# A change to a kernel

A Trainium2 kernel in Tile for eight cores. Each change is traced through the code before it is run; then its result is given, and at the end why.

## The inputs

From the reference program:

~~~python
D_MODEL = 1024
BATCH = 1
SEQ = 512
DEPTH = 2
D_FF = 2816
LRU_WIDTH = 1024
LRU_HEADS = 4
LRU_HEAD_DIM = LRU_WIDTH // LRU_HEADS
LRU_CONV = 4
LRU_PAD = (2, 1)
LRU_C = 8.0
SC_WIDTH = 512
SC_CONV = 3
SC_PAD = (1, 1)
SGU_WIDTH = 512
SGU_HEADS = 4
SGU_HEAD_DIM = SGU_WIDTH // SGU_HEADS
CHUNK = 128
N_BRANCH = 3
EPS = 1e-6
_PART = (LRU_WIDTH, LRU_WIDTH, SC_WIDTH, SC_WIDTH, SC_WIDTH,
         SGU_WIDTH, SGU_WIDTH, N_BRANCH * D_MODEL)
D_IN = sum(_PART)
SPLIT_POINTS = tuple(int(p) for p in np.cumsum(_PART)[:-1])
kernel_name = "hybrid_rglru_shortconv_sgu_encoder"
_first_inputs = setup_float32
_narrow_inputs = setup_float32
~~~

The reference program's inputs, by name, type and shape, before any split over the cores:

~~~text
x: bfloat16 [1, 512, 1024]
ffn1_pre_g: bfloat16 [2, 1024]
ffn1_w_gate: bfloat16 [2, 1024, 2816]
ffn1_w_up: bfloat16 [2, 1024, 2816]
ffn1_w_down: bfloat16 [2, 2816, 1024]
ffn1_post_g: bfloat16 [2, 1024]
mix_pre_g: bfloat16 [2, 1024]
w_in: bfloat16 [2, 1024, 7680]
lru_conv_w: bfloat16 [2, 4, 1024]
lru_conv_b: bfloat16 [2, 1024]
lru_wa: bfloat16 [2, 2, 4, 256, 256]
lru_ba: bfloat16 [2, 2, 1024]
lru_wx: bfloat16 [2, 2, 4, 256, 256]
lru_bx: bfloat16 [2, 2, 1024]
lru_lambda: bfloat16 [2, 2, 1024]
lru_w_out: bfloat16 [2, 1024, 1024]
sc_conv_w: bfloat16 [2, 3, 512]
sc_w_out: bfloat16 [2, 512, 1024]
sgu_ln_g: bfloat16 [2, 512]
sgu_ln_b: bfloat16 [2, 512]
sgu_w_s: bfloat16 [2, 4, 128, 128]
sgu_b: bfloat16 [2, 4, 128]
sgu_w_out: bfloat16 [2, 512, 1024]
w_o: bfloat16 [2, 1024, 1024]
mix_post_g: bfloat16 [2, 1024]
ffn2_pre_g: bfloat16 [2, 1024]
ffn2_w_gate: bfloat16 [2, 1024, 2816]
ffn2_w_up: bfloat16 [2, 1024, 2816]
ffn2_w_down: bfloat16 [2, 2816, 1024]
ffn2_post_g: bfloat16 [2, 1024]
~~~

## The kernel

This version passes the check below. Lines that stand in the diff are not repeated here, as marked.

~~~python
from concourse import mybir
import concourse.bass as bass
from concourse.masks import make_identity
FP = mybir.dt.float32
BF = mybir.dt.bfloat16
I32 = mybir.dt.int32
A = mybir.AluOpType
AF = mybir.ActivationFunctionType
AX = mybir.AxisListType.X
CORES = ("core_a", "core_b", "hbm")
GROUPS = [list(range(8))]
L, D, F, S = 2, 1024, 2816, 512
FS = F // 8
# ... lines 14 to 20 stand in the diff
        "ffn1_w_up": (None, None, CORES),
        "ffn1_w_down": (None, CORES, None),
        "ffn2_w_gate": (None, None, CORES),
        "ffn2_w_up": (None, None, CORES),
        "ffn2_w_down": (None, CORES, None),
        "lru_wa": (None, None, ("core_a", "core_b"), None, "hbm"),
        "lru_wx": (None, None, ("core_a", "core_b"), None, "hbm"),
        "lru_ba": (None, None, CORES),
        "lru_bx": (None, None, CORES),
        "lru_lambda": (None, None, CORES),
        "lru_w_out": (None, None, CORES),
        "sc_conv_w": (None, None, CORES),
        "sc_w_out": (None, None, CORES),
        "sgu_ln_g": (None, CORES),
        "sgu_ln_b": (None, CORES),
        "sgu_w_s": (None, ("core_a", "core_b"), None, None),
        "sgu_b": (None, ("core_a", "core_b"), None),
        "sgu_w_out": (None, None, CORES),
        "w_o": (None, CORES, None),
    }
def kernel(tc, ins, outs):
    nc = tc.nc
    V, SC, PE, GP, SY = nc.vector, nc.scalar, nc.tensor, nc.gpsimd, nc.sync
    pid = SY.partition_id()
    out = outs[0]
    with (
        tc.sbuf_pool(name="const", bufs=1) as cst,
        tc.sbuf_pool(name="wts", bufs=2) as wp,
        tc.sbuf_pool(name="act", bufs=1) as ap,
        tc.sbuf_pool(name="tmp", bufs=2) as tp,
        tc.psum_pool(name="ps", bufs=7) as ps,
        tc.psum_pool(name="pss", bufs=1) as pss,
    ):
        def bank(dt=FP, n=512):
            return ps.tile([128, n], dt, name="bank", tag="bank")
        pending = []
        meter = [0]
        def load(*args, **kw):
            pending.append((args, kw))
        def release(after=None):
            args, kw = pending.pop(0)
            d = SY.dma_start(*args, **kw)
            if after is not None:
                tc.add_manual_dep(d.ins, after.ins.name, mybir.DependencyInfo(mybir.DependencyClass.Sync, mybir.DependencyReason.DATA),
                                  reason="weight loads keep pace with the matmuls")
        def need(*tiles):
            names = {t[:].tensor.name for t in tiles}
            last = max((i for i, (a, kw) in enumerate(pending) if kw["out"].tensor.name in names), default=-1)
            for _ in range(last + 1):
                release()
        def flush():
            while pending:
                release()
        def pace(inst, columns):
            meter[0] += columns
            while meter[0] >= PACE:
                meter[0] -= PACE
                if pending:
                    release(inst)
        def group(dst, pairs):
            n = len(pairs)
            for i, (lhsT, rhs) in enumerate(pairs):
                inst = PE.matmul(dst, lhsT=lhsT, rhs=rhs, start=i == 0, stop=i == n - 1)
            cols = 1
            for d in dst.shape[1:]:
                cols *= d
            pace(inst, cols * n)
        x_in = []
        for c in range(NCH):
            t = ap.tile([128, D], BF, name=f"xin{c}", tag=f"recv{c}")
            x_in.append(t)
        def load_x(c):
            load(out=x_in[c][:], in_=ins["x"][0, c * CH:(c + 1) * CH, :])
        ident = cst.tile([128, 128], BF, name="ident")
        make_identity(nc, ident[:])
        ones = cst.tile([128, 128], BF, name="ones")
# ... lines 97 to 117 stand in the diff
            wd = wp.tile([128, 3, D], BF, name="wd", tag="wd")
            for w, n in ((wg, "gate"), (wu, "up")):
                GP.memset(w[:, :, FS:384], 0.0)
                src = ins[f"{which}_w_{n}"][l].rearrange("(p k) f -> p k f", p=128)
                for h in range(2):
                    load(out=w[:, 4 * h:4 * h + 4, 0:FS], in_=src[:, 4 * h:4 * h + 4, :])
            GP.memset(wd[96:128, 2, :], 0.0)
            src = ins[f"{which}_w_down"][l]
            for j in range(2):
                load(out=wd[:, j, :], in_=src[j * 128:(j + 1) * 128, :])
            load(out=wd[0:96, 2, :], in_=src[256:352, :])
            return wg, wu, wd
        OWN, OTH = pid * 128, (pid // 2) * 256 + (1 - pid % 2) * 128
        small = {}
        def load_small():
            with nc.allow_non_contiguous_dma(reason="small per-channel parameters"):
                t = cst.tile([128, L, 4, 2], BF, name="convw")
                for l in range(L):
                    for j, off in ((0, OWN), (1, OTH)):
                        SY.dma_start(out=t[:, l, :, j], in_=ins["lru_conv_w"][l][:, bass.ds(off, 128)].rearrange("k c -> c k"))
                small["convw"] = t
                t = cst.tile([128, L, 2], BF, name="convb")
                for j, off in ((0, OWN), (1, OTH)):
                    SY.dma_start(out=t[:, :, j], in_=ins["lru_conv_b"][:, bass.ds(off, 128)].rearrange("l c -> c l"))
                small["convb"] = t
                for n in ("lru_ba", "lru_bx", "lru_lambda"):
                    t = cst.tile([128, L, 2], BF, name=n)
                    SC.dma_start(out=t[:], in_=ins[n][:, :, :].rearrange("l r c -> c l r"))
                    small[n] = t
                t = cst.tile([128, L, 3], BF, name="scw")
                V.memset(t[:], 0.0)
                SC.dma_start(out=t[0:64], in_=ins["sc_conv_w"][:, :, :].rearrange("l k c -> c l k"))
                small["scw"] = t
            for n in ("sgu_ln_g", "sgu_ln_b"):
                t = cst.tile([128, L, 64], BF, name=n)
                SC.dma_start(out=t[:], in_=ins[n][:, :].partition_broadcast(128))
                small[n] = t
            t = cst.tile([128, L, 128], BF, name="wsr")
            SC.dma_start(out=t[:], in_=ins["sgu_w_s"][:, 0].rearrange("l p q -> p l q"))
            wst = cst.tile([128, L, 128], BF, name="wst")
            for l in range(L):
                pt = bank(BF, 128)
# ... lines 160 to 165 stand in the diff
            hb = cst.tile([128, 2, L, 2], FP, name="hb")
            V.tensor_scalar(out=hb[:, 0], in0=small["lru_ba"][:], scalar1=0.5, scalar2=None, op0=A.mult)
            V.tensor_scalar(out=hb[:, 1], in0=small["lru_bx"][:], scalar1=0.5, scalar2=None, op0=A.mult)
            small["hb"] = hb
            hc = cst.tile([128, 2, L, 2], FP, name="hc")
            sp = cst.tile([128, L, 2], FP, name="sp")
            SC.activation(sp[:], small["lru_lambda"][:], AF.Softplus, scale=-1.0)
            V.tensor_scalar(out=hc[:, 0], in0=sp[:], scalar1=4.0, scalar2=None, op0=A.mult)
            V.tensor_scalar(out=hc[:, 1], in0=sp[:], scalar1=-4.0, scalar2=None, op0=A.mult)
            small["hc"] = hc
            cb = cst.tile([128, L, 2], FP, name="cb")
            V.tensor_copy(out=cb[:], in_=small["convb"][:])
            small["cb"] = cb
            for l in range(L):
                dg = cst.tile([128, 2, 4, 128], BF, name=f"diag{l}")
                for j in range(2):
                    for k in range(4):
                        V.tensor_scalar(out=dg[:, j, k, :], in0=ident[:], scalar1=small["convw"][:, l, k, j:j + 1],
                                        scalar2=None, op0=A.mult)
                small[f"diag{l}"] = dg
                ds = cst.tile([128, 3, 128], BF, name=f"sdiag{l}")
                for k in range(3):
                    V.tensor_scalar(out=ds[:, k, :], in0=ident[:], scalar1=small["scw"][:, l, k:k + 1],
                                    scalar2=None, op0=A.mult)
                small[f"sdiag{l}"] = ds
        def mix_weights(l):
            src = ins["w_in"][l].rearrange("(p k) c -> p k c", p=128)
            w = {}
            def cols(name, parts):
                t = wp.tile([128, 8, 128], BF, name=name, tag=name)
                o = 0
                for off, n in parts:
                    for k in range(0, 8, 512 // n):
                        load(out=t[:, k:k + 512 // n, o:o + n], in_=src[:, k:k + 512 // n, bass.ds(off, n)])
                    o += n
                w[name] = t
            cols("wx0", [(OWN + 1024, 128)])
            cols("wx1", [(OTH + 1024, 128)])
            cols("wP", [(pid * 64 + 2048, 64), (pid * 64 + 3584, 64)])
            cols("wQ", [(pid * 64 + 2560, 64), (pid * 64 + 4096, 64)])
            cols("wR", [(pid * 64 + 3072, 128)])
            cols("wG", [(OWN, 128)])
            t = wp.tile([128, 2, 2, 2, 128], BF, name="wrx", tag="wrx")
            for i, n in enumerate(("lru_wa", "lru_wx")):
                for r in range(2):
                    for kk, off in ((0, (pid % 2) * 128), (1, (1 - pid % 2) * 128)):
                        load(out=t[:, i, r, kk, :], in_=ins[n][l, r, 0][bass.ds(off, 128), :])
            w["wrx"] = t
            for b in range(3):
                cols(f"wm{b}", [(OWN + 4608 + b * 1024, 128)])
            t = wp.tile([128, 8, 128], BF, name="wla", tag="wla")
            for h in range(2):
                load(out=t[:, 4 * h:4 * h + 4, :], in_=ins["lru_w_out"][l][h * 512:(h + 1) * 512].rearrange("(r p) d -> p r d", p=128))
            w["wla"] = t
            t = wp.tile([128, 8, 128], BF, name="wbc", tag="wbc")
            load(out=t[0:64], in_=ins["sc_w_out"][l].rearrange("(r p) d -> p r d", p=64))
            load(out=t[64:128], in_=ins["sgu_w_out"][l].rearrange("(r p) d -> p r d", p=64))
            w["wbc"] = t
            t = wp.tile([128, D], BF, name="wo", tag="wo")
            load(out=t[:], in_=ins["w_o"][l])
            w["wo"] = t
            return w
# ... lines 228 to 239 stand in the diff
        def exchange(kind, dst, src, stream, **kw):
            with tc.collective(replica_groups=GROUPS, shared_outs=[dst], sems=1, stream=stream) as cc:
                (recv,) = cc.sems
                n = cc.remote_dma_broadcast_einops(dst, src, remote_sem=recv, **kw)
                cc.wait_inc(recv, n, acquire=[dst])
        def mean_sq(v, tag):
# ... lines 246 to 298 stand in the diff
            pg, pu = bank(), bank()
            for p, wt in ((pg, wg), (pu, wu)):
                need(wt)
                for j in range(3):
                    group(p[:, j * CH:(j + 1) * CH], [(wt[:, k, j * 128:(j + 1) * 128], xn[:, :, k, :]) for k in range(8)])
            sg = tp.tile([128, 3 * CH], BF, name="silu", tag="silu")
            SC.activation(sg[:], pg[:, 0:3 * CH], AF.Silu)
            h = tp.tile([128, 3, CH], BF, name="hT", tag="hT")
            V.tensor_tensor(out=h[:].rearrange("p j t -> p (j t)"), in0=pu[:, 0:3 * CH], in1=sg[:], op=A.mult)
            acc = (bank(), bank())
            need(wd)
            for dt in range(8):
# ... lines 311 to 446 stand in the diff
        for c in range(1, NCH):
            pending.insert(2 + 2 * c, ((), dict(out=x_in[c][:], in_=ins["x"][0, c * CH:(c + 1) * CH, :])))
        flush()
        xn = []
        ss = cst.tile([128, NCH], FP, name="ss")
        for c in range(NCH):
            junk = tp.tile([128, D], BF, name="junkx", tag="at")
            SC.activation(junk[:], x_in[c][:], AF.Square, accum_out=ss[:, c:c + 1])
            V.tensor_scalar(out=ss[:, c:c + 1], in0=ss[:, c:c + 1], scalar1=1.0 / D, scalar2=EPS, op0=A.mult, op1=A.add)
            rs = rsqrt(ss[:, c:c + 1], 1, "x")
            xs = tp.tile([128, D], BF, name="xs", tag="tt")
            V.tensor_scalar(out=xs[:], in0=x_in[c][:], scalar1=rs[:], scalar2=None, op0=A.mult)
            pt = bank(BF, 1024)
            for k in range(8):
                PE.transpose(pt[:, k * 128:(k + 1) * 128], xs[:].rearrange("t (m k) -> t k m", k=8)[:, k, :], ident[:])
# ... lines 462 to 468 stand in the diff
                    SC.activation(dst, src, AF.Identity, scale=g)
            xn.append(every)
        def own_tokens():
            xown = ap.tile([NCH * T, D], BF, name="xown", tag="xc")
            for c in range(NCH):
                SY.dma_start(out=xown[c * T:(c + 1) * T, :], in_=ins["x"][0, bass.ds(pid * T + c * CH, T), :])
            pT = bank(BF, 1024)
            for k in range(8):
                PE.transpose(pT[:, k * 64:(k + 1) * 64], xown[:].rearrange("t (m k) -> t k m", k=8)[:, k, :], ident[0:64, 0:64])
            for c in range(NCH):
# ... lines 479 to 507 stand in the diff
~~~

## The check

Each version is built for the chip and then run in the instruction-level simulator with its race detector on. The run must end, and the outputs must be finite and agree with the reference within bounds. A version can fail by a data race, a semaphore race, a deadlock, NaN or inf, wrong values, a read of memory that it has not written, or a refusal by the build. The simulator fills memory that was never written with NaN and refuses most reads of bytes that still belong to an earlier tile. Tile gives a tile its slot at its first write; tiles of one tag take their slots in the order in which the code first writes them, while other ready work may be reordered; a deadlock over slots is found when the kernel is built.

## Change 1, to the kernel above

~~~diff
--- before.py
+++ after.py
@@ -14,7 +14,9 @@
 NCH, CH = 4, 128
 T = CH // 8
 EPS = 1e-6
+RS_MAGIC, RS_A, RS_B, RS_C = 1597300000.0, -3.255914072501267, 4.765339421607826, 0.39848988
 PACE = 2200
+EPS_HI = 135 * 2.0**-27
 def input_shard_spec():
     return {
         "ffn1_w_gate": (None, None, CORES),
@@ -97,21 +99,17 @@
         V.memset(ones[:], 1.0 / D)
         one_row = cst.tile([1, 128], BF, name="one_row")
         V.memset(one_row[:], 1.0)
+        eps_row = cst.tile([1, 2, 128], BF, name="eps_row")
+        V.memset(eps_row[:, 0, :], EPS_HI)
+        V.memset(eps_row[:, 1, :], EPS - EPS_HI)
         gains = {}
-        for n, mul in (("ffn1_pre_g", 1.0), ("ffn1_post_g", 0.5), ("mix_pre_g", 1.0), ("mix_post_g", 1.0),
-                       ("ffn2_pre_g", 1.0), ("ffn2_post_g", 0.5)):
+        for n, mul in (("ffn1_pre_g", RS_C), ("ffn1_post_g", 0.5 * RS_C), ("mix_pre_g", RS_C), ("mix_post_g", RS_C),
+                       ("ffn2_pre_g", RS_C), ("ffn2_post_g", 0.5 * RS_C)):
             raw = cst.tile([128, L, 8], BF, name=n + "_b")
             SC.dma_start(out=raw[:], in_=ins[n][:, :].rearrange("l (p k) -> p l k", p=128))
-            if mul != 1.0:
-                g = cst.tile([128, L, 8], FP, name=n)
-                V.tensor_scalar(out=g[:], in0=raw[:], scalar1=mul, scalar2=None, op0=A.mult)
-                raw = g
-            gains[n] = raw
-            if n == "ffn1_pre_g":
-                gain_f = {}
-                g = cst.tile([128, L, 8], FP, name=n + "_f")
-                V.tensor_copy(out=g[:], in_=raw[:])
-                gain_f[n] = g
+            g = cst.tile([128, L, 8], FP, name=n)
+            V.tensor_scalar(out=g[:], in0=raw[:], scalar1=mul, scalar2=None, op0=A.mult)
+            gains[n] = g
         def ffn_weights(l, which):
             wg = wp.tile([128, 8, 384], BF, name="wg", tag="wg")
             wu = wp.tile([128, 8, 384], BF, name="wu", tag="wu")
@@ -160,6 +158,9 @@
                 PE.transpose(pt[:], t[:, l, :], ident[:])
                 V.tensor_copy(out=wst[:, l, :], in_=pt[:])
             small["wst"] = wst
+            t = cst.tile([128, L, 64], FP, name="ln_g")
+            V.tensor_scalar(out=t[:], in0=small["sgu_ln_g"][:], scalar1=RS_C, scalar2=None, op0=A.mult)
+            small["ln_g"] = t
             t = cst.tile([1, L, 128], BF, name="sgub")
             SC.dma_start(out=t[:], in_=ins["sgu_b"][:, :, :].rearrange("l o p -> o l p"))
             small["sgub"] = t
@@ -228,12 +229,12 @@
         def rsqrt(x, n, tag):
             y = tp.tile([128, n], FP, name="rs_y", tag=f"rs_y{tag}")
             t = tp.tile([128, n], FP, name="rs_t", tag=f"rs_t{tag}")
-            V.tensor_scalar(out=y[:].bitcast(I32), in0=x.bitcast(I32), scalar1=-0.5, scalar2=1597463007.0,
-                            op0=A.mult, op1=A.add)
-            for _ in range(2):
-                V.scalar_tensor_tensor(out=t[:], in0=y[:], scalar=-0.5, in1=y[:], op0=A.mult, op1=A.mult)
-                V.tensor_tensor(out=t[:], in0=t[:], in1=x, op=A.mult)
-                V.scalar_tensor_tensor(out=y[:], in0=t[:], scalar=1.5, in1=y[:], op0=A.add, op1=A.mult)
+            p = tp.tile([128, n], FP, name="rs_p", tag=f"rs_p{tag}")
+            V.tensor_scalar(out=y[:].bitcast(I32), in0=x.bitcast(I32), scalar1=-0.5, scalar2=RS_MAGIC, op0=A.mult, op1=A.add)
+            V.tensor_tensor(out=t[:], in0=y[:], in1=y[:], op=A.mult)
+            V.tensor_tensor(out=t[:], in0=t[:], in1=x, op=A.mult)
+            V.scalar_tensor_tensor(out=p[:], in0=t[:], scalar=RS_A, in1=t[:], op0=A.add, op1=A.mult)
+            V.scalar_tensor_tensor(out=y[:], in0=p[:], scalar=RS_B, in1=y[:], op0=A.add, op1=A.mult)
             return y
         def bcast_tok(g):
             return g.unsqueeze(2).to_broadcast([128, 8, T])
@@ -246,53 +247,64 @@
             sq = tp.tile([128, 8, T], BF, name="sq", tag="sq" + tag)
             SC.activation(sq[:], v, AF.Square)
             ms = pss.tile([128, T], FP, name="ms", tag="ms")
+            for i in range(2):
+                PE.matmul(ms[:], lhsT=eps_row[:, i, :], rhs=one_row[:, 0:T], start=i == 0, stop=False)
             for k in range(8):
-                PE.matmul(ms[:], lhsT=ones[:], rhs=sq[:, k, :], start=k == 0, stop=k == 7)
-            xs = tp.tile([128, T], FP, name="msx", tag="msx" + tag)
-            V.tensor_scalar(out=xs[:], in0=ms[:], scalar1=EPS, scalar2=None, op0=A.add)
-            return rsqrt(xs[:], T, tag)
+                PE.matmul(ms[:], lhsT=ones[:], rhs=sq[:, k, :], start=False, stop=k == 7)
+            return rsqrt(ms[:], T, tag)
         xT = [None] * NCH
-        def spread(c, acc, scale):
+        def spread(c, acc, scale, exit):
             send = ap.tile([128, 8, 8, T], BF, name=f"send{c}", tag=f"send{c}")
             recv = ap.tile([128, 8, 8 * T], BF, name=f"recv{c}", tag=f"recv{c}")
             for h in range(2):
                 dst = send[:, :, 4 * h:4 * h + 4, :].rearrange("p s k t -> p k s t")
                 srcp = acc[h][:].rearrange("p (k s t) -> p k s t", k=4, s=8)
-                if h == 0:
+                if h == 0 or not exit:
                     SC.activation(dst, srcp, AF.Identity, scale=scale)
                 else:
                     V.tensor_scalar(out=dst, in0=srcp, scalar1=scale, scalar2=None, op0=A.mult)
             exchange("a2a", recv[:], send[:].rearrange("p s k t -> p s (k t)"), f"c{c}", rearrange="R p S f -> S p R f")
+            if exit:
+                pf = bank()
+                for r in range(8):
+                    PE.matmul(pf[:, 0:128], lhsT=ident[:], rhs=recv[:, r, :], start=r == 0, stop=r == 7)
+                return pf[:, 0:128].rearrange("p (k t) -> p k t", k=8), V
             f = tp.tile([128, 8, T], FP, name="fsum", tag="fsum")
             V.tensor_reduce(out=f[:].rearrange("p k t -> p (k t)"), in_=recv[:].rearrange("p r f -> p f r"), op=A.add, axis=AX)
-            return f
-        def residual(c, f, gpost, gnext):
-            rs = mean_sq(f[:], "a")
+            return f[:], GP
+        def residual(c, fe, gpost, gnext):
+            f, E = fe
+            rs = mean_sq(f, "a")
             sg = tp.tile([128, 8, T], FP, name="sg", tag="sg")
-            V.tensor_tensor(out=sg[:], in0=f[:], in1=bcast_tok(gpost), op=A.mult)
+            E.tensor_tensor(out=sg[:], in0=f, in1=bcast_tok(gpost), op=A.mult)
             V.tensor_tensor(out=sg[:], in0=sg[:], in1=rs[:].unsqueeze(1).to_broadcast([128, 8, T]), op=A.mult)
-            xn = ap.tile([128, 8, T], FP, name=f"xT{c}", tag=f"xT{c}", bufs=2)
-            V.tensor_tensor(out=xn[:], in0=sg[:], in1=xT[c], op=A.add)
-            xT[c] = xn[:]
             mine = ap.tile([128, 8, T], BF, name=f"mine{c}", tag=f"mine{c}")
+            every = ap.tile([128, 8, 8, T], BF, name=f"every{c}", tag=f"every{c}")
             if gnext is None:
-                V.tensor_copy(out=mine[:], in_=xn[:])
+                V.tensor_tensor(out=mine[:], in0=sg[:], in1=xT[c], op=A.add)
+            else:
+                xn = ap.tile([128, 8, T], FP, name=f"xT{c}", tag=f"xT{c}", bufs=2)
+                V.tensor_tensor(out=xn[:], in0=sg[:], in1=xT[c], op=A.add)
+                xT[c] = xn[:]
+                rs = mean_sq(xn[:], "b")
+                xg = tp.tile([128, 8, T], FP, name="xg", tag="xg")
+                GP.tensor_tensor(out=xg[:], in0=xn[:], in1=bcast_tok(gnext), op=A.mult)
+                V.tensor_tensor(out=mine[:], in0=xg[:], in1=rs[:].unsqueeze(1).to_broadcast([128, 8, T]), op=A.mult)
+            exchange("ag", every[:].rearrange("p r k t -> p r (k t)"), mine[:].rearrange("p k t -> p (k t)"), f"c{c}",
+                     repeat="R p f -> S p R f")
+            if gnext is None:
                 pt = bank(BF, 1024)
                 for k in range(8):
-                    PE.transpose(pt[0:T, k * 128:(k + 1) * 128], mine[:, k, :], ident[:])
-                row = ap.tile([T, D], BF, name=f"row{c}", tag=f"send{c}")
-                SC.copy(row[:].rearrange("t (m k) -> t k m", k=8), pt[0:T, :].rearrange("t (k m) -> t k m", k=8))
-                fin = ap.tile([T, 8, D], BF, name=f"fin{c}", tag="big", bufs=2)
-                exchange("ag", fin[:], row[:], f"c{c}", repeat="R p f -> S p R f")
-                SY.dma_start(out=out[0, c * CH:(c + 1) * CH, :].rearrange("(r t) d -> t r d", r=8), in_=fin[:])
-                return None
-            rs = mean_sq(xn[:], "b")
-            xg = tp.tile([128, 8, T], FP, name="xg", tag="xg")
-            V.tensor_tensor(out=xg[:], in0=xn[:], in1=bcast_tok(gnext), op=A.mult)
-            V.tensor_tensor(out=mine[:], in0=xg[:], in1=rs[:].unsqueeze(1).to_broadcast([128, 8, T]), op=A.mult)
-            every = ap.tile([128, 8, 8, T], BF, name=f"every{c}", tag=f"every{c}")
-            exchange("ag", every[:].rearrange("p r k t -> p r (k t)"), mine[:].rearrange("p k t -> p (k t)"), f"c{c}",
-                     repeat="R p f -> S p R f")
+                    PE.transpose(pt[:, k * 128:(k + 1) * 128], every[:, :, k, :], ident[:])
+                row = ap.tile([128, D], BF, name=f"row{c}", tag=f"recv{c}")
+                for h, eng in enumerate((SY, SC)):
+                    dst = row[:, 512 * h:512 * h + 512].rearrange("t (m k) -> t k m", k=8)
+                    src = pt[:].rearrange("t (k m) -> t k m", k=8)[:, :, 64 * h:64 * h + 64]
+                    if h == 0:
+                        SC.copy(dst, src)
+                    else:
+                        V.tensor_copy(out=dst, in_=src)
+                    eng.dma_start(out=out[0, c * CH:(c + 1) * CH, 512 * h:512 * h + 512], in_=row[:, 512 * h:512 * h + 512])
             return every
         def ffn(xn, w):
             wg, wu, wd = w
@@ -311,136 +323,184 @@
                 group(acc[dt // 4][:, (dt % 4) * CH:(dt % 4 + 1) * CH],
                       [(wd[:, j, :].rearrange("p (m k) -> p k m", k=8)[:, dt, :], h[:, j, :]) for j in range(3)])
             return acc
-        def mixer(l, xn, w):
+        def mixer(l, xn, w, order):
+            rise = order[0] < order[-1]
+            last = order[-1]
+            W = ((0, S - CH - 2), (S - CH - 2, S)) if rise else ((CH + 2, S), (0, CH + 2))
             xl = ap.tile([128, 2, S + 3], BF, name="xl", tag="xl")
             GP.memset(xl[:, :, 0:2], 0.0)
             GP.memset(xl[:, :, S + 2:S + 3], 0.0)
             gg = ap.tile([128, S], BF, name="gg", tag="gg")
-            Pt = ap.tile([128, S], BF, name="Pt", tag="Pt")
-            Qt = ap.tile([128, S], BF, name="Qt", tag="Qt")
+            QP = ap.tile([128, 2, S], BF, name="QP", tag="QP")
             cx = ap.tile([128, S + 2], BF, name="cx", tag="cx")
             GP.memset(cx[:], 0.0)
             th = ap.tile([128, 3, S], BF, name="th", tag="th")
             vt = ap.tile([128, NCH, 64], FP, name="vt", tag="vt")
             st = ap.tile([128, NCH, 2], FP, name="st", tag="st")
-            for c in range(NCH):
+            stg = ap.tile([128, 8, NCH, 2], FP, name="stg", tag="stg")
+            vn = ap.tile([128, NCH, 128], BF, name="vn", tag="vn")
+            GP.memset(vn[:, :, 0:64], 0.0)
+            pbc = ap.tile([128, S], BF, name="pbc", tag="pbc")
+            def proj(p, j, wn, c):
+                need(w[wn])
+                group(p[:, j * CH:(j + 1) * CH], [(w[wn][:, k, :], xn[c][:, :, k, :]) for k in range(8)])
+            def front(c):
                 s0, s1 = c * CH, (c + 1) * CH
-                def proj(p, j, wn):
-                    need(w[wn])
-                    group(p[:, j * CH:(j + 1) * CH], [(w[wn][:, k, :], xn[c][:, :, k, :]) for k in range(8)])
                 px = bank()
-                proj(px, 0, "wx0")
-                proj(px, 1, "wx1")
+                proj(px, 0, "wx0", c)
+                proj(px, 1, "wx1", c)
                 V.tensor_copy(out=xl[:, :, 2 + s0:2 + s1], in_=px[:, 0:2 * CH].rearrange("p (j t) -> p j t", j=2))
                 pg = bank()
-                for j, n in enumerate(("wQ", "wP", "wR", "wG")):
-                    proj(pg, j, n)
-                SC.activation(Qt[64:128, s0:s1], pg[64:128, 0:CH], AF.Gelu_apprx_tanh)
-                SC.activation(Pt[64:128, s0:s1], pg[64:128, CH:2 * CH], AF.Gelu_apprx_tanh)
-                SC.activation(gg[:, s0:s1], pg[:, 3 * CH:4 * CH], AF.Gelu_apprx_tanh)
-                V.tensor_copy(out=Qt[0:64, s0:s1], in_=pg[0:64, 0:CH])
-                V.tensor_copy(out=Pt[0:64, s0:s1], in_=pg[0:64, CH:2 * CH])
-                V.tensor_tensor(out=cx[0:64, 1 + s0:1 + s1], in0=pg[0:64, 2 * CH:3 * CH], in1=Qt[0:64, s0:s1], op=A.mult)
+                for j, n in enumerate(("wQ", "wP", "wG", "wR")):
+                    proj(pg, j, n, c)
+                g1 = tp.tile([128, 3 * CH], FP, name="g1", tag="g1")
+                SC.activation(g1[:], pg[:, 0:3 * CH], AF.Square)
+                V.scalar_tensor_tensor(out=g1[:], in0=g1[:], scalar=1 / 0.044715, in1=pg[:, 0:3 * CH], op0=A.add, op1=A.mult)
+                SC.activation(g1[:], g1[:], AF.Tanh, scale=0.044715 * 0.7978845608028654)
+                V.scalar_tensor_tensor(out=QP[64:128, :, s0:s1], in0=g1[64:128, 0:2 * CH].rearrange("p (j t) -> p j t", j=2), scalar=1.0,
+                                       in1=pg[64:128, 0:2 * CH].rearrange("p (j t) -> p j t", j=2), op0=A.add, op1=A.mult)
+                V.tensor_copy(out=QP[0:64, :, s0:s1], in_=pg[0:64, 0:2 * CH].rearrange("p (j t) -> p j t", j=2))
+                V.scalar_tensor_tensor(out=gg[:, s0:s1], in0=g1[:, 2 * CH:3 * CH], scalar=1.0, in1=pg[:, 2 * CH:3 * CH],
+                                       op0=A.add, op1=A.mult)
+                V.tensor_tensor(out=cx[0:64, 1 + s0:1 + s1], in0=pg[0:64, 3 * CH:4 * CH], in1=QP[0:64, 0, s0:s1], op=A.mult)
                 pv = bank(BF, 128)
-                PE.transpose(pv[:], Qt[:, s0:s1], ident[:])
-                SC.activation(vt[:, c, :], pv[:, 64:128], AF.Identity, accum_out=st[:, c, 0:1])
+                PE.transpose(pv[:], QP[:, 0, s0:s1], ident[:])
+                SC.activation(vt[:, c, :], pv[:, 64:128], AF.Identity, scale=0.5, accum_out=st[:, c, 0:1])
                 junk = tp.tile([128, 64], FP, name="junk", tag="junk")
                 SC.activation(junk[:], vt[:, c, :], AF.Square, accum_out=st[:, c, 1:2])
+            def merge(c):
                 pm = bank()
                 for b in range(3):
-                    proj(pm, b, f"wm{b}")
-                SC.activation(th[:, :, s0:s1], pm[:, 0:3 * CH].rearrange("p (b t) -> p b t", b=3), AF.Tanh, scale=0.5)
-            stg = ap.tile([128, 8, NCH * 2], FP, name="stg", tag="stg")
-            exchange("ag", stg[:], st[:].rearrange("p c s -> p (c s)"), "st", repeat="R p f -> S p R f")
-            sm = tp.tile([128, NCH, 2], FP, name="sm", tag="sm")
-            V.tensor_reduce(out=sm[:].rearrange("p c s -> p (c s)"), in_=stg[:].rearrange("p r f -> p f r"), op=A.add, axis=AX)
-            V.tensor_scalar(out=sm[:], in0=sm[:], scalar1=1.0 / 512, scalar2=None, op0=A.mult)
-            var = tp.tile([128, NCH], FP, name="var", tag="var")
-            V.scalar_tensor_tensor(out=var[:], in0=sm[:, :, 0], scalar=-1.0, in1=sm[:, :, 0], op0=A.mult, op1=A.mult)
-            V.tensor_tensor(out=var[:], in0=var[:], in1=sm[:, :, 1], op=A.add)
-            V.tensor_scalar(out=var[:], in0=var[:], scalar1=0.0, scalar2=EPS, op0=A.max, op1=A.add)
-            rs = rsqrt(var[:], NCH, "v")
-            for c in range(NCH):
-                V.tensor_scalar(out=vt[:, c, :], in0=vt[:, c, :], scalar1=sm[:, c, 0:1], scalar2=rs[:, c:c + 1],
-                                op0=A.subtract, op1=A.mult)
-            V.tensor_tensor(out=vt[:], in0=vt[:], in1=small["sgu_ln_g"][:, l].unsqueeze(1).to_broadcast([128, NCH, 64]), op=A.mult)
-            vn = ap.tile([128, NCH, 128], BF, name="vn", tag="vn")
-            GP.memset(vn[:, :, 0:64], 0.0)
-            V.tensor_tensor(out=vn[:, :, 64:128], in0=vt[:], in1=small["sgu_ln_b"][:, l].unsqueeze(1).to_broadcast([128, NCH, 64]), op=A.add)
-            pbc = ap.tile([128, S], BF, name="pbc", tag="pbc")
-            pmx = bank()
-            for c in range(NCH):
-                PE.matmul(pmx[:, c * CH:(c + 1) * CH], lhsT=vn[:, c, :], rhs=small["wst"][:, l, :], start=True, stop=False)
-                PE.matmul(pmx[:, c * CH:(c + 1) * CH], lhsT=one_row[:], rhs=small["sgub"][:, l, :], start=False, stop=True)
-            V.tensor_tensor(out=pbc[64:128, :], in0=pmx[64:128, :], in1=Pt[64:128, :], op=A.mult)
-            psc = bank()
-            for k in range(3):
-                PE.matmul(psc[:], lhsT=small[f"sdiag{l}"][:, k, :], rhs=cx[:, k:k + S], start=k == 0, stop=k == 2)
-            V.tensor_tensor(out=pbc[0:64, :], in0=psc[0:64, :], in1=Pt[0:64, :], op=A.mult)
-            pbcg = ap.tile([128, 8, S], BF, name="pbcg", tag="big", bufs=2)
-            exchange("ag", pbcg[:], pbc[:], "bc", repeat="R p f -> S p R f")
+                    proj(pm, b, f"wm{b}", c)
+                SC.activation(th[:, :, c * CH:(c + 1) * CH], pm[:, 0:3 * CH].rearrange("p (b t) -> p b t", b=3), AF.Tanh, scale=0.5)
+            def layernorm(c0, c1):
+                n = c1 - c0
+                exchange("ag", stg[:, :, c0:c1, :].rearrange("p r c s -> p r (c s)"), st[:, c0:c1, :].rearrange("p c s -> p (c s)"),
+                         "st", repeat="R p f -> S p R f")
+                sm = tp.tile([128, n, 2], FP, name="sm", tag="sm")
+                V.tensor_reduce(out=sm[:].rearrange("p c s -> p (c s)"),
+                                in_=stg[:, :, c0:c1, :].rearrange("p r c s -> p (c s) r"), op=A.add, axis=AX)
+                V.tensor_scalar(out=sm[:], in0=sm[:], scalar1=1.0 / 512, scalar2=None, op0=A.mult)
+                var = tp.tile([128, n], FP, name="var", tag="var")
+                V.scalar_tensor_tensor(out=var[:], in0=sm[:, :, 0], scalar=-1.0, in1=sm[:, :, 0], op0=A.mult, op1=A.mult)
+                V.tensor_tensor(out=var[:], in0=var[:], in1=sm[:, :, 1], op=A.add)
+                V.tensor_scalar(out=var[:], in0=var[:], scalar1=0.0, scalar2=EPS, op0=A.max, op1=A.add)
+                rs = rsqrt(var[:], n, "v")
+                for c in range(c0, c1):
+                    V.tensor_scalar(out=vt[:, c, :], in0=vt[:, c, :], scalar1=sm[:, c - c0, 0:1], scalar2=rs[:, c - c0:c - c0 + 1],
+                                    op0=A.subtract, op1=A.mult)
+                V.tensor_tensor(out=vt[:, c0:c1], in0=vt[:, c0:c1],
+                                in1=small["ln_g"][:, l].unsqueeze(1).to_broadcast([128, n, 64]), op=A.mult)
+                V.tensor_tensor(out=vn[:, c0:c1, 64:128], in0=vt[:, c0:c1],
+                                in1=small["sgu_ln_b"][:, l].unsqueeze(1).to_broadcast([128, n, 64]), op=A.add)
+                pmx = bank()
+                for c in range(c0, c1):
+                    o = (c - c0) * CH
+                    PE.matmul(pmx[:, o:o + CH], lhsT=vn[:, c, :], rhs=small["wst"][:, l, :], start=True, stop=False)
+                    PE.matmul(pmx[:, o:o + CH], lhsT=one_row[:], rhs=small["sgub"][:, l, :], start=False, stop=True)
+                V.scalar_tensor_tensor(out=pbc[64:128, c0 * CH:c1 * CH], in0=pmx[64:128, 0:n * CH], scalar=0.5,
+                                       in1=QP[64:128, 1, c0 * CH:c1 * CH], op0=A.mult, op1=A.mult)
+            pbcg = [None, None]
+            def gather_bc(i):
+                w0, w1 = W[i]
+                n = w1 - w0
+                psc = bank()
+                for k in range(3):
+                    PE.matmul(psc[:, 0:n], lhsT=small[f"sdiag{l}"][:, k, :], rhs=cx[:, k + w0:k + w1], start=k == 0, stop=k == 2)
+                V.tensor_tensor(out=pbc[0:64, w0:w1], in0=psc[0:64, 0:n], in1=QP[0:64, 1, w0:w1], op=A.mult)
+                t = ap.tile([128, 8, n], BF, name=f"pbcg{i}", tag=f"pbcg{i}")
+                exchange("ag", t[:], pbc[:, w0:w1], "bc", repeat="R p f -> S p R f")
+                pbcg[i] = t
             xc = ap.tile([128, 2, S], BF, name="xc", tag="xc")
-            for j in range(2):
-                pc = bank()
-                group(pc[:], [(small[f"diag{l}"][:, j, k, :], xl[:, j, k:k + S]) for k in range(4)])
-                SC.activation(xc[:, j, :], pc[:], AF.Identity, bias=small["cb"][:, l, j:j + 1])
-            need(w["wrx"])
-            zt = {}
-            for i in range(2):
+            zr, ti, at, tt, a2, hs = ([tp.tile([128, S], FP, name=n, tag=n) for r in range(2)] for n in ("zt0", "zt1", "at", "tt", "a2", "h"))
+            def lru(i):
+                w0, w1 = W[i]
+                n = w1 - w0
+                for j in range(2):
+                    pc = bank()
+                    group(pc[:, 0:n], [(small[f"diag{l}"][:, j, k, :], xl[:, j, k + w0:k + w1]) for k in range(4)])
+                    if j:
+                        V.tensor_scalar(out=xc[:, j, w0:w1], in0=pc[:, 0:n], scalar1=small["cb"][:, l, j:j + 1], scalar2=None, op0=A.add)
+                    else:
+                        SC.activation(xc[:, j, w0:w1], pc[:, 0:n], AF.Identity, bias=small["cb"][:, l, j:j + 1])
+                need(w["wrx"])
+                for g, z in ((0, zr), (1, ti)):
+                    for r in range(2):
+                        pz = bank()
+                        group(pz[:, 0:n], [(w["wrx"][:, g, r, kk, :], xc[:, kk, w0:w1]) for kk in range(2)])
+                        SC.activation(z[r][:, w0:w1], pz[:, 0:n], AF.Tanh, scale=0.5, bias=small["hb"][:, g, l, r:r + 1])
                 for r in range(2):
-                    pz = bank()
-                    group(pz[:], [(w["wrx"][:, i, r, kk, :], xc[:, kk, :]) for kk in range(2)])
-                    t = tp.tile([128, S], FP, name="zt", tag=f"zt{i}")
-                    SC.activation(t[:], pz[:], AF.Tanh, scale=0.5, bias=small["hb"][:, i, l, r:r + 1])
-                    zt[i, r] = t
-            at, tt, a2, hs = [], [], [], []
-            for r in range(2):
-                t = tp.tile([128, S], FP, name="at", tag="at")
-                SC.activation(t[:], zt[0, r][:], AF.Exp, scale=small["hc"][:, 1, l, r:r + 1], bias=small["hc"][:, 1, l, r:r + 1])
-                at.append(t)
-                t = tp.tile([128, S], FP, name="tt", tag="tt")
-                SC.activation(t[:], zt[0, r][:], AF.Tanh, scale=small["hc"][:, 0, l, r:r + 1], bias=small["hc"][:, 0, l, r:r + 1])
-                tt.append(t)
-            for r in range(2):
-                t = tp.tile([128, S], FP, name="a2", tag="a2")
-                V.tensor_tensor(out=t[:], in0=at[r][:], in1=at[r][:], op=A.mult)
-                V.scalar_tensor_tensor(out=t[:], in0=t[:], scalar=1.0, in1=tt[r][:], op0=A.add, op1=A.mult)
-                a2.append(t)
-            for r in range(2):
-                SC.activation(tt[r][:], a2[r][:], AF.Sqrt, scale=0.25)
-                ti = zt[1, r]
-                V.scalar_tensor_tensor(out=ti[:], in0=ti[:], scalar=1.0, in1=xc[:, 0, :], op0=A.add, op1=A.mult)
-                V.tensor_tensor(out=ti[:], in0=ti[:], in1=tt[r][:], op=A.mult)
-                h = tp.tile([128, S], FP, name="h", tag="h")
-                o = slice(None) if r == 0 else slice(None, None, -1)
-                V.tensor_tensor_scan(h[:, o], at[r][:, o], ti[:, o], 0.0, A.mult, A.add)
-                hs.append(h)
-            V.tensor_tensor(out=hs[0][:], in0=hs[0][:], in1=hs[1][:], op=A.add)
-            pa = ap.tile([128, S], BF, name="pa", tag="pa")
-            V.tensor_tensor(out=pa[:], in0=hs[0][:], in1=gg[:], op=A.mult)
-            pag = ap.tile([128, 8, S], BF, name="pag", tag="big", bufs=2)
-            exchange("ag", pag[:], pa[:], "a", repeat="R p f -> S p R f")
-            need(w["wbc"], w["wla"], w["wo"])
-            yb, yc, ya = bank(), bank(), bank()
-            group(yb[:], [(w["wbc"][0:64, k, :], pbcg[0:64, k, :]) for k in range(8)])
-            group(yc[:], [(w["wbc"][64:128, k, :], pbcg[64:128, k, :]) for k in range(8)])
-            group(ya[:], [(w["wla"][:, k, :], pag[:, k, :]) for k in range(8)])
-            mb = tp.tile([128, S], FP, name="mb", tag="zt0")
-            mc = tp.tile([128, S], FP, name="mc", tag="zt1")
-            V.scalar_tensor_tensor(out=mb[:], in0=th[:, 1, :], scalar=1.0, in1=yb[:], op0=A.add, op1=A.mult)
-            V.scalar_tensor_tensor(out=mc[:], in0=th[:, 2, :], scalar=1.0, in1=yc[:], op0=A.add, op1=A.mult)
-            V.tensor_tensor(out=mb[:], in0=mb[:], in1=mc[:], op=A.add)
+                    SC.activation(at[r][:, w0:w1], zr[r][:, w0:w1], AF.Exp, scale=small["hc"][:, 1, l, r:r + 1],
+                                  bias=small["hc"][:, 1, l, r:r + 1])
+                    SC.activation(tt[r][:, w0:w1], zr[r][:, w0:w1], AF.Tanh, scale=small["hc"][:, 0, l, r:r + 1],
+                                  bias=small["hc"][:, 0, l, r:r + 1])
+                for r in range(2):
+                    a, q, u = at[r][:, w0:w1], a2[r][:, w0:w1], ti[r][:, w0:w1]
+                    V.tensor_tensor(out=q, in0=a, in1=a, op=A.mult)
+                    V.scalar_tensor_tensor(out=q, in0=q, scalar=1.0, in1=tt[r][:, w0:w1], op0=A.add, op1=A.mult)
+                    V.scalar_tensor_tensor(out=u, in0=u, scalar=1.0, in1=xc[:, 0, w0:w1], op0=A.add, op1=A.mult)
+                for r in range(2):
+                    SC.activation(tt[r][:, w0:w1], a2[r][:, w0:w1], AF.Sqrt, scale=0.25)
+                    V.tensor_tensor(out=ti[r][:, w0:w1], in0=ti[r][:, w0:w1], in1=tt[r][:, w0:w1], op=A.mult)
+                scan(0 if rise else 1, w0, w1)
+            def scan(r, lo, hi):
+                if r == 0:
+                    init = hs[0][:, lo - 1:lo] if lo else 0.0
+                    V.tensor_tensor_scan(hs[0][:, lo:hi], at[0][:, lo:hi], ti[0][:, lo:hi], init, A.mult, A.add)
+                else:
+                    init = hs[1][:, hi:hi + 1] if hi < S else 0.0
+                    o = slice(hi - 1, lo - 1 if lo else None, -1)
+                    V.tensor_tensor_scan(hs[1][:, o], at[1][:, o], ti[1][:, o], init, A.mult, A.add)
+            mbc = ap.tile([128, S], FP, name="mbc", tag="mbc")
             mm = ap.tile([128, S], BF, name="mm", tag="mm")
-            ma = tp.tile([128, S], FP, name="ma", tag="a2")
-            V.scalar_tensor_tensor(out=ma[:], in0=th[:, 0, :], scalar=1.0, in1=ya[:], op0=A.add, op1=A.mult)
-            V.tensor_tensor(out=mm[:], in0=ma[:], in1=mb[:], op=A.add)
-            res = []
-            for c in range(NCH):
+            def ybc(i):
+                w0, w1 = W[i]
+                n = w1 - w0
+                need(w["wbc"])
+                yb, yc = bank(), bank()
+                group(yb[:, 0:n], [(w["wbc"][0:64, k, :], pbcg[i][0:64, k, :]) for k in range(8)])
+                group(yc[:, 0:n], [(w["wbc"][64:128, k, :], pbcg[i][64:128, k, :]) for k in range(8)])
+                mc = tp.tile([128, n], FP, name="mc", tag="mc", bufs=1)
+                V.scalar_tensor_tensor(out=mbc[:, w0:w1], in0=th[:, 1, w0:w1], scalar=1.0, in1=yb[:, 0:n], op0=A.add, op1=A.mult)
+                V.scalar_tensor_tensor(out=mc[:], in0=th[:, 2, w0:w1], scalar=1.0, in1=yc[:, 0:n], op0=A.add, op1=A.mult)
+                GP.tensor_tensor(out=mbc[:, w0:w1], in0=mbc[:, w0:w1], in1=mc[:], op=A.add)
+            def leave(c):
+                s0, s1 = c * CH, (c + 1) * CH
+                scan(1 if rise else 0, s0, s1)
+                h = tp.tile([128, CH], FP, name="hh", tag="hh")
+                V.tensor_tensor(out=h[:], in0=hs[0][:, s0:s1], in1=hs[1][:, s0:s1], op=A.add)
+                pa = ap.tile([128, CH], BF, name=f"pa{c}", tag=f"pa{c}")
+                V.scalar_tensor_tensor(out=pa[:], in0=h[:], scalar=0.5, in1=gg[:, s0:s1], op0=A.mult, op1=A.mult)
+                pag = ap.tile([128, 8, CH], BF, name=f"pag{c}", tag=f"pag{c}")
+                exchange("ag", pag[:], pa[:], f"c{c}", repeat="R p f -> S p R f")
+                need(w["wla"], w["wo"])
+                ya = bank()
+                group(ya[:, 0:CH], [(w["wla"][:, k, :], pag[:, k, :]) for k in range(8)])
+                ma = tp.tile([128, CH], FP, name="ma", tag="ma")
+                V.scalar_tensor_tensor(out=ma[:], in0=th[:, 0, s0:s1], scalar=1.0, in1=ya[:, 0:CH], op0=A.add, op1=A.mult)
+                V.tensor_tensor(out=mm[:, s0:s1], in0=ma[:], in1=mbc[:, s0:s1], op=A.add)
                 acc = (bank(), bank())
                 for dt in range(8):
                     group(acc[dt // 4][:, (dt % 4) * CH:(dt % 4 + 1) * CH],
-                          [(w["wo"][:].rearrange("p (m k) -> p k m", k=8)[:, dt, :], mm[:, c * CH:(c + 1) * CH])])
-                res.append(spread(c, acc, 0.5))
+                          [(w["wo"][:].rearrange("p (m k) -> p k m", k=8)[:, dt, :], mm[:, s0:s1])])
+                return residual(c, spread(c, acc, 0.5, True), gains["mix_post_g"][:, l, :], gains["ffn2_pre_g"][:, l, :])
+            lo, hi = min(order[:-1]), max(order[:-1]) + 1
+            for c in order[:-1]:
+                front(c)
+            front(last)
+            lru(0)
+            lru(1)
+            layernorm(lo, hi)
+            gather_bc(0)
+            layernorm(last, last + 1)
+            gather_bc(1)
+            for c in order:
+                merge(c)
+            ybc(0)
+            ybc(1)
+            res = [None] * NCH
+            for c in order[::-1]:
+                res[c] = leave(c)
             return res
         load_x(0)
         wf = ffn_weights(0, "ffn1")
@@ -462,7 +522,7 @@
             every = ap.tile([128, 8, 8, T], BF, name=f"every{c}", tag=f"every{c}")
             for k in range(8):
                 src, dst = pt[:, k * 128:(k + 1) * 128].rearrange("p (r t) -> p r t", r=8), every[:, :, k, :]
-                g = gain_f["ffn1_pre_g"][:, 0, k:k + 1]
+                g = gains["ffn1_pre_g"][:, 0, k:k + 1]
                 if k % 2:
                     V.tensor_scalar(out=dst, in0=src, scalar1=g, scalar2=None, op0=A.mult)
                 else:
@@ -479,29 +539,29 @@
                 t = ap.tile([128, 8, T], FP, name=f"xT{c}", tag=f"xT{c}", bufs=2)
                 V.tensor_copy(out=t[:], in_=pT[:, 0:512].rearrange("p (k c t) -> p k c t", k=8, c=NCH)[:, :, c, :])
                 xT[c] = t[:]
+        order = list(range(NCH))
         for l in range(L):
             if l == 0:
                 wm = mix_weights(0)
-            nxt = []
-            for c in range(NCH):
+            nxt = [None] * NCH
+            for c in order:
                 acc = ffn(xn[c], wf)
                 if l == 0 and c == 0:
                     own_tokens()
-                f = spread(c, acc, 1.0)
-                nxt.append(residual(c, f, gains["ffn1_post_g"][:, l, :], gains["mix_pre_g"][:, l, :]))
+                nxt[c] = residual(c, spread(c, acc, 1.0, False), gains["ffn1_post_g"][:, l, :], gains["mix_pre_g"][:, l, :])
             xn = nxt
             if l == 0:
                 load_small()
             wf = ffn_weights(l, "ffn2")
-            fs = mixer(l, xn, wm)
-            xn = [residual(c, fs[c], gains["mix_post_g"][:, l, :], gains["ffn2_pre_g"][:, l, :]) for c in range(NCH)]
+            xn = mixer(l, xn, wm, order)
+            order = order[::-1]
             if l + 1 < L:
                 wm = mix_weights(l + 1)
                 wf2 = ffn_weights(l + 1, "ffn1")
-            nxt = []
-            for c in range(NCH):
-                f = spread(c, ffn(xn[c], wf), 1.0)
-                nxt.append(residual(c, f, gains["ffn2_post_g"][:, l, :], gains["ffn1_pre_g"][:, l + 1, :] if l + 1 < L else None))
+            nxt = [None] * NCH
+            for c in order:
+                nxt[c] = residual(c, spread(c, ffn(xn[c], wf), 1.0, False), gains["ffn2_post_g"][:, l, :],
+                                  gains["ffn1_pre_g"][:, l + 1, :] if l + 1 < L else None)
             xn = nxt
             if l + 1 < L:
                 wf = wf2
~~~

### Trace

1. The hunks in order.
 - Constants: `RS_MAGIC`, `RS_A`, `RS_B`, `RS_C`, `EPS_HI`.
 - Gains: new `eps_row`; every gain becomes an FP tile scaled by `RS_C`; `gain_f` goes.
 - `load_small`: FP tile `ln_g`.
 - `rsqrt`: one polynomial step, new tag `rs_p*`.
 - `mean_sq`: epsilon by matmul, `rsqrt` reads PSUM tile `ms`.
 - `spread`/`residual`: `exit` path through bank `pf`; engine choice `E`; `mine`, `every`, `row` (tag `recv{c}`) in the last residual.
 - `mixer`: windows `W`, tiles `QP`, `g1`, `pbcg0/1`, `pa{c}`, `pag{c}`, `mbc`, split `stg`, scans in pieces, `order`.
 - Main loop: order reversal.

2. Does the shorter `rsqrt` still give 1/sqrt? With t = y*y*x, the result is y(t² + A t + B), and the missing factor `RS_C` sits in gains. At t = 1 the bracket is 1 - 3.2559 + 4.7653 = 2.5094, times 0.39849 is 1.0000. At t = 0.9: 2.645 × 0.39849 = 1.0540 against 1.0541. At 1.03: 0.9853 against 0.9853. Consumers: tags "a" and "b" meet gains with `RS_C` (post gains `0.5 * RS_C` where 0.5 stood); tag "x" meets `gains["ffn1_pre_g"]`; tag "v" meets `small["ln_g"]`. No user is left unscaled.

3. Is the epsilon right and legal? `EPS_HI` is 135·2^-27 = 1.0058e-6, with 135 in 8 bits, so exact in bf16; the remainder is about -5.8e-9. `eps_row[:, i, :]` is [1,128], `one_row[:, 0:T]` [1,16], output [128,16]. The first has `start=True`; the eight `ones` matmuls have `start=False`, so they add. The Trainium skill's PSUM page gives one clearing matmul first and the rest without as the form of an accumulation chain, and `ms` owns its bank (seven `bank` slots plus one). Both halves are memset at setup.

4. Are PSUM operands legal in `rsqrt`? `x.bitcast(I32)` is the only tensor input of the first op; `in0=t[:], in1=x` has one PSUM input. VectorE may take one PSUM tensor input, so both are legal. `p` is written before it is read.

5. Does GpSimd ever touch PSUM? `E` is `GP` only when `spread` returns `f[:]`, an SBUF tile; with `pf` it returns `V`. The other GP `tensor_tensor` uses are `xg` from `xn` and gains, and `mbc`, `mc`, and the GP memsets fill pool tiles such as `xl`, `cx` and `vn`: all SBUF. `pf` itself is `ident` times `recv[:, r, :]` summed over eight r into 128 columns, the same sum as the reduce. Closed.

6. GELU: Square, then (x² + 1/0.044715)·x, then Tanh with scale 0.044715·0.79788 gives tanh(0.79788(x + 0.044715x³)). Adding 1 and multiplying by x gives 2·gelu. The halves: `vt` uses `scale=0.5`, `pbc` uses `scalar=0.5` against `QP[64:128, 1]`, `pa` uses `scalar=0.5` against `gg`. Column order is now Q, P, G, R; `gg` reads 2CH:3CH and `cx` reads 3CH:4CH, matching the tuple. All partition starts agree (64 with 64, 0 with 0).

7. Windows. Layer 0, rising: W = (0,382), (382,512). Conv reads `xl` up to index 3+382 = 385 exclusive, token 382, present. `layernorm(0,3)` writes `pbc[64:128, 0:384]`, `gather_bc(0)` reads 0:382 after writing the lower half 0:382. `layernorm(3,4)` writes 384:512; window 382:512 finds 382:384 from the first call. Layer 1, order [3,2,1,0]: W = (130,512), (0,130). `lo, hi` = 1, 4, upper half 128:512; then chunk 0 gives 0:128, and 128:130 is already there. No unwritten column.

8. Scans. Rising: scan 0 over 0:382 with 0.0, then 382:512 with `hs[0][:, 381:382]`. Then `leave` in 3,2,1,0: scan 1 over 384:512 with 0.0, next 256:384 from `hs[1][:, 384:385]`, `slice(383, 255, -1)`; the last is `slice(127, None, -1)`. Falling: scan 1 over `slice(511, 129, -1)`, then `slice(129, None, -1)` from column 130; `leave` 0,1,2,3 carries scan 0 from 127, 255, 383. Every initial column is written earlier. Same-engine reads of a scan's last column need a semaphore; Tile supplies it from the tracked tiles.

9. Split `stg`: three chunks into `stg[:, :, 0:3, :]`, later column 3. In each, c and s merge (strides 2 and 1), and the reduce reads the same slice, transposed to put r last. `sm` and `rs` are indexed by `c - c0`, so 0..2 then 0. The ready signalling inside `tc.collective` is not printed; destination and `acquire` name the same slice.

10. Slots. Do two tiles per tag exceed two buffers? `zt0`, `zt1`, `at`, `tt`, `a2`, `h` each have exactly two per layer, and layer 1's first writes follow layer 0's last `leave`. Nothing later in the same mixer takes these tags; `mb`, `mc`, `ma` no longer share them. Tag `mc` with one buffer: `ybc(0)`'s GP add releases it before `ybc(1)`. Banks: `leave` takes `ya`, two `acc`, then `pf`, each with readers that depend only on earlier work. At most four open at once of seven. No cycle.

11. Does a new `every{c}` overwrite one still being read? `merge(c)`, the last reader in the mixer, stands before any `leave`, so the slot wait is satisfiable. `ffn` output chunks use it likewise. `row{c}` takes the slot of `recv{c}` after `tensor_reduce` has consumed it. `xT{c}` has two buffers for old and new.

12. Loading: pending order is wx0, wx1, wP, wQ, wR, wG, wrx, wm, wla, wbc, wo. `need` for `wrx` precedes the merges, then `wbc`, then `wla`, `wo`; each releases everything ahead of it, so the new order of use strands no load.

13. Final output. `every[:, :, k, :]` is 128 × (8,16), transposed to tokens r·16+t by channel p, and channel is p·8+k; `row` is viewed as "(m k) -> k m" with m halves of 64, matching `pt` columns 64h:64h+64. The two DMAs write disjoint 512-column halves. The transpose takes a three-dimensional input; `group` already passes that shape as a moving operand, and an access pattern carries it, but the builder's shape check in `transpose` is not visible. ACT and VectorE both read bank `pt`; Tile serializes same-bank pairs of two engines within a tile.

14. Space: `big` held 2 × 16 KiB because of `fin`; it goes. New: `pbcg` 8 KiB, `pag` 8 KiB, `g1` 3 KiB, `mbc` 2 KiB, `mc` about 1.5 KiB, and small tiles. The sum does not grow materially.

15. Nothing traced fails. The riskiest new access is the window seam in `pbc`, columns 382:384 and 128:130, closed by `layernorm(lo, hi)` covering whole chunks past the seam. Remaining doubt lies in the three-dimensional transpose input and in partial-tile collectives. The forecast is a pass.

Verdict before the run: it passes the check (chance of passing: 77 in 100).

### Result

The version was refused by the build.

~~~text
AssertionError: matmul: the stationary operand (lhsT) lowers to [[1024, 128], [128, 8], [1, 16]], which must be a [K, M] pattern with exactly one free dimension (got 3 dims including the partition dim); slice or rearrange lhsT so its free dims merge (the compiler back end: "RHS AP can only have one free dimension")
~~~

## Trying a fix

The message gives the pattern of a stationary operand: partitions [1024, 128], then two free dims, [128, 8] and [1, 16]. In `every`, [128, 8, 8, T] with T = 16, a partition's row is 8·8·16 = 1024 elements and r steps 8·16 = 128. Fixing k leaves r and t, which do not merge, since 16 steps of 1 end short of 128. That is `every[:, :, k, :]` in the new `PE.transpose` of the last `residual`. Step 13 likened it to the moving operand in `group`, but a transpose loads its data as `lhsT`. One repair is to put the 128 tokens of each k side by side. One copy into k-major order does so and leaves the exchange alone. The other printed stationary operands have one free dim.

~~~diff
--- before.py
+++ after.py
@@ -294,7 +294,9 @@
                      repeat="R p f -> S p R f")
             if gnext is None:
+                pack = ap.tile([128, 8, 128], BF, name=f"pack{c}", tag=f"send{c}")
+                V.tensor_copy(out=pack[:].rearrange("p k (r t) -> p k r t", r=8), in_=every[:].rearrange("p r k t -> p k r t"))
                 pt = bank(BF, 1024)
                 for k in range(8):
-                    PE.transpose(pt[:, k * 128:(k + 1) * 128], every[:, :, k, :], ident[:])
+                    PE.transpose(pt[:, k * 128:(k + 1) * 128], pack[:, k, :], ident[:])
                 row = ap.tile([128, D], BF, name=f"row{c}", tag=f"recv{c}")
                 for h, eng in enumerate((SY, SC)):
~~~

`pack[:, k, :]` has one free dim of 128 with step 1, tokens in order r·16+t. The tile takes 2 KiB in the slot of `send{c}`, which has the same size and was already reused at this point by the old `row`, so space does not grow. The copy has three free dims, as the copies in `spread` do. The build had reached the last residual, so remaining risk lies in the new copy, the lines after the transpose and the rest of the build, and in values, races and slot order found later. Chance of passing: 77 in 100.

The patched version passed the check.

The run confirms that the packed copy satisfies the build and that values and races pass too; the patched version was not run on a chip. The patch cures the fault for the check and keeps the change whole. It gives up direct use of `every`: one more VectorE copy, in the slot of `send{c}`, precedes the transposes. Transposing `mine` before the exchange, as the earlier kernel did, would undo this part of the change.

## Why change 1 failed

The rule that decides, exactly one free dimension for `lhsT`, comes from the build's message. The Trainium skill's TensorE page supplies the role: it gives a transpose as `out = in.T @ identity` and a matmul as `lhsT.T @ rhs`, so the transposed input is the stationary operand. Before the change these lines transposed `mine[:, k, :]`, one contiguous run of T elements, and gathered the finished rows.

On a chip. The build refuses this version, so no program exists and nothing reaches a chip.

The trace in hindsight. Step 13 went wrong. It reached the line and wrote that "`group` already passes that shape as a moving operand, and an access pattern carries it". Legality was carried from the moving operand to the stationary one without asking which role a transpose input takes. The printed code shows the difference: `xn[c][:, :, k, :]` is always the `rhs`, while the `lhsT` slices have one free dimension, such as `wt[:, k, j * 128:(j + 1) * 128]` or the rearranged `wd` cut at `[:, dt, :]`. The other printed transposes also pass one, for example `xs[:].rearrange("t (m k) -> t k m", k=8)[:, k, :]` and `QP[:, 0, s0:s1]`. Whether the two free dimensions merge could have been tested from the shape of `every` beforehand.

Step 15 kept the shape only as a remaining doubt, and named the `pbc` seam as the riskiest access. Its forecast of a pass was refuted by the build. The patched version passed with the seam unchanged.

To carry over. When a change feeds a gathered tile to a PE transpose, treat the input as `lhsT` and write out its strides: its free dimensions must merge into one, even where the same slice is accepted as `rhs`.
